# A change to a kernel

A Trainium2 kernel in Tile. Each change is traced through the code before it is run; then its result is given, and at the end why.

## The inputs

From the reference program:

~~~python
D_MODEL = 1024
BATCH = 1
SEQ = 256
DEPTH = 1
N_META = 16
BLOCK = 128
PAD_FRONT = BLOCK - N_META
HEAD_DIM = 64
FOX_HEADS = 8
SWA_Q_HEADS = 8
SWA_KV_HEADS = 2
WINDOW = 128
N_BUCKETS = 32
MAX_DISTANCE = 128
D_FF = 2816
EPS = 1e-6
NEG = -1e30
FORGET_BIAS_INIT = 2.0
FOX_W = FOX_HEADS * HEAD_DIM
SWA_QW = SWA_Q_HEADS * HEAD_DIM
SWA_KVW = SWA_KV_HEADS * HEAD_DIM
D_IN = 3 * FOX_W + FOX_HEADS + SWA_QW + 2 * SWA_KVW + 2 * D_MODEL
DEPTH_2 = 2
N_MIXERS = 2
N_A = (DEPTH_2 + 1) // 2
N_B = DEPTH_2 // 2
CHUNK = 128
A_WIDTH = D_MODEL
A_GROUPS = 8
A_GROUP_DIM = A_WIDTH // A_GROUPS
N_HEADS = 8
HEAD_DIM_2 = D_MODEL // N_HEADS // 2
V_HEAD_DIM = 2 * HEAD_DIM_2
QK_WIDTH = N_HEADS * 2 * HEAD_DIM_2
V_WIDTH = N_HEADS * V_HEAD_DIM
Q_BLOCK = 128
ROT_DIM = HEAD_DIM_2 // 4
ROPE_THETA = 500000.0
D_FF_2 = 4 * D_MODEL
PLE_DIM = 256
MAX_POS_OFFSET = 4096
RMS_EPS = 1e-6
LN_EPS = 1e-5
SUBLN_EPS = 1e-5
_drawn_inputs = setup_inputs
def setup_inputs(seed=0):
    out = dict(first_inputs(seed))
    for name, value in second_inputs(seed + 1).items():
        if name != "x":
            out[name + "_2"] = value
    return out
def setup_inputs(seed=0):
    import zlib
    import numpy as np
    out = dict(_drawn_inputs(seed))
    spreads = {}
    factors = {'forget_bias': 28.88,
     'fox_q_norm': 3.124,
     'fox_k_norm': 3.106,
     'swa_q_norm': 5.824,
     'swa_k_norm': 6.53,
     'swa_sinks': 8.0,
     'g_ple_pre_2': 4.957,
     'a_ln_g_2': 3.549,
     'a_ln_b_2': 7.77,
     'b_lam_q1_2': 8.0,
     'b_lam_k1_2': 4.471,
     'b_lam_q2_2': 8.0,
     'b_subln_g_2': 2.701,
     'ple_b_gate_2': 25.636}
    for name, (base, spread) in spreads.items():
        noise = np.random.default_rng([zlib.crc32(name.encode()), seed]).standard_normal(out[name].shape)
        drawn = base * np.exp(spread * noise) if base else spread * noise
        out[name] = __import__('jax').numpy.asarray(drawn.astype(out[name].dtype))
    for name, factor in factors.items():
        out[name] = (out[name] * factor).astype(out[name].dtype)
    return out
~~~

## The kernel

This version passes the check below. Parts that the changes do not touch are left out, as marked.

~~~python
import math
from collections import deque
from contextlib import ExitStack
import numpy as np
import concourse.bass as bass
import concourse.tile as tile
from concourse import mybir
from concourse._compat import with_exitstack
F32 = mybir.dt.float32
F32R = mybir.dt.float32r
I32 = mybir.dt.int32
ACT = mybir.ActivationFunctionType
ALU = mybir.AluOpType
PSUM = bass.MemoryType.PSUM
D = 1024
KD = 8
T = 272
M0 = 16
S = 256
# ... lines 20 to 26 stand in the diff
OH0 = 271
OH1 = 383
OHL = OH0 + OH1
TOK3 = [(0, 128), (128, 128), (256, 16)]
TOK2 = [(0, 128), (128, 128)]
PC = {}
def _pcols():
    n = 0
    for name in ["ffn1_norm", "mix_norm", "ffn2_norm"]:
        PC[name] = n
        n += 8
    for name in ["g_mix_pre", "g_mix_post", "g_ffn_pre", "g_ffn_post", "g_ple_pre", "g_ple_post", "ple_b_gate"]:
        for i in range(2):
            PC[name, i] = n
            n += 8
    for name in ["fox_q_norm", "fox_k_norm", "swa_q_norm", "swa_k_norm", "forget_bias", "subln_g"]:
        PC[name] = n
        n += 1
    for name, w in [("swa_sinks", 8), ("lam_q", 2), ("lam_k", 2), ("w_fa", 64)]:
# ... lines 46 to 49 left out
CC = {"ident": 0, "ones": 128, "bones": 256, "mask": 258, "tril": 530, "invf": 658, "sgn": 659, "end": 660}
# ... lines 51 to 82 left out
def kernel_body(ctx, tc, hT_in, w_in_all, par_in, cst_in, oh_in, tab_in, pT_in, pos_in,
                           ln_in, wsT_in, out, plan, upto=99):
    nc = tc.nc
    PEe, V, A, G = nc.tensor, nc.vector, nc.scalar, nc.gpsimd
    perm = ctx.enter_context(tc.tile_pool(name="perm", bufs=1))
    wst_p = ctx.enter_context(tc.tile_pool(name="wst", bufs=1))
    whl_p = ctx.enter_context(tc.tile_pool(name="whl", bufs=1))
    big = ctx.enter_context(tc.tile_pool(name="big", bufs=1))
    tmp = ctx.enter_context(tc.tile_pool(name="tmp", bufs=2))
    ps_p = ctx.enter_context(tc.tile_pool(name="ps", bufs=1, space=PSUM))
# ... lines 93 to 108 left out
    def prep_hi(u, n=1, dst=None):
        if u < n_units:
            h = dst if dst is not None else whl_p.tile([128, 1024], F32R, name="wh", tag="wh", bufs=LOOK + 3)
            for c in parts(n):
                A.activation(out=h[:, c], in_=stage[u][:, c], func=ACT.Copy)
            whi[u] = h
    def prep_lo(u, n=1, dst=None):
        if u < n_units:
            l = dst if dst is not None else whl_p.tile([128, 1024], F32R, name="wl", tag="wl", bufs=LOOK + 2)
# ... lines 118 to 122 left out
    def ahead(tag=None):
        hi, lo = None, None
        if tag:
            st["look"] += 1
            t = big.tile([128, 2, 1024], F32R, name="wx", tag=tag)
# ... lines 128 to 131 left out
    def ahead_at(extra, n):
        if isinstance(extra.get(n), int):
            st["look"] = extra[n]
        elif n in extra:
            ahead(extra[n])
    def need(u):
        while st["u"] <= u + st["look"]:
            ahead()
    side = []
    def start(gen):
        s = [0, gen, False]
        side.append(s)
        return s
    def step(s):
        try:
            s[0] = next(s[1])
            if s[0] is None:
                s[0] = 1
        except StopIteration:
            s[2] = True
            side.remove(s)
    def pump():
        for s in list(side):
# ... lines 155 to 157 left out
    def drain(s=None):
        if s is None:
            while side:
                for x in list(side):
                    if not x[2]:
                        step(x)
        else:
            while not s[2]:
                step(s)
    def block(name, k, m, n=1):
        pump()
        b = st["b"]
        st["b"] += n
        for i in range(n):
            plan.append((name, k, m + i))
        u, o = divmod(b, 8)
        need(u)
        return whi[u][:, o * 128:(o + n) * 128], wlo[u][:, o * 128:(o + n) * 128]
    def mm3(ps, wh, wl, xh, xl, first, last):
        PEe.matmul(ps, lhsT=wh, rhs=xh, start=first, stop=False)
        PEe.matmul(ps, lhsT=wh, rhs=xl, start=False, stop=False)
        PEe.matmul(ps, lhsT=wl, rhs=xh, start=False, stop=last)
    def mmps():
# ... lines 181 to 187 stand in the diff
            stages = [evac(m, ps[i][:, 0:ncol]) or [] for i, m in enumerate(g)]
            for j in range(max(len(x) for x in stages) - keep):
                for x in stages:
                    if j < len(x) - keep:
                        x[j]()
            for f in held:
                f()
            held[:] = [x[j] for j in range(-keep, 0) for x in stages if x]
# ... lines 196 to 202 stand in the diff
                if i >= 4 or (n == 0 and i < lead) or (len(g) == 1 and spare):
                    spare -= len(g) == 1
                    ps.append(aux("o"))
                else:
                    ps.append(mmps())
            for k in range(K):
                xh, xl = rhs(k)
                ws = []
                for i, m in enumerate(g):
                    ahead_at(extra, nb)
                    nb += 1
                    wh, wl = block(name, k, m)
                    if len(g) == 1 or k >= TUNE['first']:
                        mm3(ps[i][:, 0:ncol], wh, wl, xh, xl, k == 0, k == K - 1)
                    else:
                        ws.append(wh)
                        PEe.matmul(ps[i][:, 0:ncol], lhsT=wh, rhs=xh, start=k == 0, stop=False)
                        PEe.matmul(ps[i][:, 0:ncol], lhsT=wl, rhs=xh, start=False, stop=False)
                for i, wh in enumerate(ws):
                    PEe.matmul(ps[i][:, 0:ncol], lhsT=wh, rhs=xl, start=False, stop=k == K - 1)
            out.append((g, ps))
            if n or not late:
                for o in out:
                    take(*o)
                out = []
        for f in held:
            f()
    def slot(i, shape, dt, name):
        return big.tile(shape, dt, name=name, tag=f"slot{i}")
    def tt(shape, name, dt=F32, bufs=2):
        return tmp.tile(shape, dt, name=name, tag=name, bufs=bufs)
    def ta(shape, name):
        return tmp.tile(shape, F32, name=name, tag="ring", bufs=6)
    cst = perm.tile([128, CC["end"]], F32, name="cst")
    par = perm.tile([128, PC["end"]], F32, name="par")
    hT = perm.tile([128, KD, T], F32, name="hT")
    xt = {}
    def C(name, n, p=128):
        return cst[0:p, CC[name]:CC[name] + n]
    def P(name, j=0, n=1, p=128):
        return par[0:p, PC[name] + j:PC[name] + j + n]
# ... lines 244 to 255 left out
    ident = C("ident", 128)
    ones = C("ones", 128)
    nhalf = perm.tile([128, 32], F32, name="nhalf")
    G.memset(nhalf, -0.5)
    scrap = perm.tile([128, 1], F32, name="scrap")
    def split_x(src, gcol, hi, lo):
        A.activation(out=hi, in_=src, func=ACT.Copy, scale=gcol)
        V.scalar_tensor_tensor(out=lo, in0=src, scalar=gcol, in1=hi.bitcast(F32), op0=ALU.mult, op1=ALU.subtract)
    def split_hi(src, hi):
        A.activation(out=hi, in_=src, func=ACT.Copy)
    def split_lo(src, hi, lo):
        V.tensor_tensor(out=lo, in0=src, in1=hi.bitcast(F32), op=ALU.subtract)
    def split(src, hi, lo):
        split_hi(src, hi)
        split_lo(src, hi, lo)
    def split_xh(src, gcol, hi):
        A.activation(out=hi, in_=src, func=ACT.Copy, scale=gcol)
    def split_xl(src, gcol, hi, lo):
        V.scalar_tensor_tensor(out=lo, in0=src, scalar=gcol, in1=hi.bitcast(F32), op0=ALU.mult, op1=ALU.subtract)
    def touch(func):
        A.activation(out=scrap, in_=nhalf[:, 0:1], func=func, scale=-1.0)
    class Sq:
        def __init__(self, ncol, sep=1):
            self.n, self.ncol, self.s, self.sep, self.rest = 0, ncol, [], sep, None
        def square(self, src, s=None):
            s = s if s is not None else tt([128, self.ncol], "acc" if self.n == 0 else "sq", bufs=2 if self.n == 0 else 4)
            A.activation(out=s, in_=src, func=ACT.Square)
            if self.n == 0:
                self.acc = s
            self.s.append(s)
            self.n += 1
        def accum(self, i):
            if 0 < i < KD - self.sep:
                V.tensor_tensor(out=self.acc, in0=self.acc, in1=self.s[i], op=ALU.add)
        def later(self, first, step):
            yield first
            for i in range(1, KD - self.sep):
                self.accum(i)
                yield step
        def add(self, src):
            self.square(src)
            self.accum(self.n - 1)
    res = {}
    def norm_gen(sq, ncol, eps, waits, copy=True, only_eps=False):
        toks = TOK3 if ncol == T else TOK2
# ... lines 301 to 304 left out
        if sq.rest:
            drain(sq.rest)
        st = [sa[:, 0:1], sa[:, 1:2] if one else sb[:, 0:1], sb[:, 1:2]]
        def stat(b, src, first, last):
            c0, n = toks[b]
            PEe.matmul(st[b][0:n], lhsT=src[:, c0:c0 + n], rhs=ones[:, 0:1], start=first, stop=last)
# ... lines 311 to 333 left out
        G.tensor_tensor(out=r[:, 0:2], in0=r[:, 0:2], in1=nhalf[:, 0:2], op=ALU.pow)
# ... lines 335 to 340 left out
        for b, (c0, n) in enumerate(toks):
            PEe.matmul(rp[:, c0:c0 + n], lhsT=r[0:n, b:b + 1].to_broadcast([n, 128]), rhs=ident[0:n, 0:n], start=True, stop=True)
        res["Rp"] = rp
        if copy:
            R = tt([128, T], "R")
# ... lines 346 to 350 left out
    def xr(c0, ncol):
        h, l = xt["h"], xt["l"]
        return lambda k: (h[:, k, c0:c0 + ncol], l[:, k, c0:c0 + ncol])
    def resid(c0, gnext, sq):
        def f(m, ps):
# ... lines 356 to 358 left out
            def act():
                split_xh(h, g, hi)
                sq.square(h)
            def vec():
                split_xl(h, g, hi, lo)
                sq.accum(m)
            return [act, vec]
        return f
    def finish(c0=M0):
# ... lines 368 to 372 left out
    sq = Sq(T, 0)
# ... lines 374 to 399 left out
    def swiglu(tag, ncol, sq, gnext, after):
        c0 = T - ncol
        rg = start(norm_gen(sq, ncol, EPS, WAITS[tag]))
        per = 7 if ncol == T else 8
        ah = [slot(i, [128, per, ncol], F32R, "ah") for i in range((FF + per - 1) // per)]
        al = [slot(4 + i, [128, per, ncol], F32R, "al") for i in range((FF + per - 1) // per)]
        pend = {}
        def evac(m, ps):
            drain(rg)
            R = res["R"][:, 0:ncol]
            t = ta([128, T], "t")[:, 0:ncol]
            V.tensor_tensor(out=t, in0=ps, in1=R, op=ALU.mult)
            if m < FF:
                pend[m] = t
                return [lambda: A.activation(out=t, in_=t, func=ACT.Silu), lambda: None]
            j = m - FF
            hi, lo = ah[j // per][:, j % per], al[j // per][:, j % per]
            def product():
                V.tensor_tensor(out=t, in0=t, in1=pend.pop(j), op=ALU.mult)
            return [lambda: None, product, lambda: split_hi(t, hi), lambda: split_lo(t, hi, lo)]
        touch(ACT.Silu)
        gemm(tag + "_w_in", [[0, FF, 1, FF + 1]] + [[m] for j in range(2, FF) for m in (j, FF + j)],
             KD, xr(c0, ncol), ncol, evac, 2)
        after()
        new_x()
        sq2 = Sq(ncol, 0)
        gemm(tag + "_w_out", [[m] for m in range(KD)], FF,
             lambda k: (ah[k // per][:, k % per], al[k // per][:, k % per]), ncol, resid(c0, gnext, sq2))
# ... lines 428 to 430 left out
    def bias_vectors():
        oh = big.tile([33, OHL], F32, name="oh", tag="f")
        tab = tmp.tile([33, 8], F32, name="tab", tag="tab", bufs=1)
        G.memset(tab[32:33, :], NEG)
        G.dma_start(out=oh, in_=oh_in)
        G.dma_start(out=tab[0:32, :], in_=tab_in)
        lq = tt([64, 2], "lq", bufs=1)
        V.tensor_tensor(out=lq, in0=P("lam_q", 0, 2, 64), in1=P("lam_k", 0, 2, 64), op=ALU.mult)
        yield 24
        e = big.tile([8, OHL], F32, name="eb", tag="ep")
        for c0, n in ((0, OH0), (OH0, OH1)):
            ps = aux("t")
            PEe.matmul(ps[0:8, 0:n], lhsT=tab, rhs=oh[:, c0:c0 + n], start=True, stop=True)
            A.activation(out=e[:, c0:c0 + n], in_=ps[0:8, 0:n], func=ACT.Copy)
            yield 3
        G.dma_start(out=ebd, in_=e)
        G.dma_start(out=ebr, in_=bass.AP(ebd.tensor, ebd.offset, [[0, 128], [1, 8 * OHL]]))
        ps = aux("t")
        PEe.matmul(ps[:, 0:2], lhsT=ones[0:64, :], rhs=lq, start=True, stop=True)
        yield 3
        le = tt([128, 2], "le", bufs=1)
        A.activation(out=le, in_=ps[:, 0:2], func=ACT.Exp)
        yield 8
        lam = perm.tile([128, 2], F32, name="lam")
        V.tensor_tensor(out=lam[:, 0:1], in0=le[:, 1:2], in1=le[:, 0:1], op=ALU.subtract)
        V.tensor_scalar(out=lam[:, 0:1], in0=lam[:, 0:1], scalar1=LAMBDA_INIT, scalar2=None, op0=ALU.subtract)
        V.tensor_scalar(out=lam[:, 1:2], in0=P("subln_g"), scalar1=1.0 - LAMBDA_INIT, scalar2=None, op0=ALU.mult)
        rot["nlam"], rot["g"] = lam[:, 0:1], lam[:, 1:2]
    rot = {}
# ... lines 460 to 476 stand in the diff
        xs = xr(M0, S)
        s0 = big.tile([128, 1744], F32, name="s0", tag="slot0")
# ... lines 479 to 558 stand in the diff
            yield TUNE['fg'][0]
            A.activation(out=e, in_=e, func=ACT.Exp)
            yield TUNE['fg'][1]
            V.tensor_scalar(out=e, in0=e, scalar1=1.0, scalar2=None, op0=ALU.add)
            A.activation(out=e, in_=e, func=ACT.Ln)
            yield TUNE['fg'][2]
            V.scalar_tensor_tensor(out=e, in0=z, scalar=0.0, in1=e, op0=ALU.min, op1=ALU.subtract)
            c = ta([8, T], "fc")
# ... lines 567 to 581 stand in the diff
            for b, (t0, n) in enumerate(TOK3):
                PEe.transpose(pv[0:n, 128 * b:128 * b + 128], raw[:, t0:t0 + n], ident)
            A.activation(out=dst[:, 0:2, c0:c0 + 128], in_=pv[:, 0:256].rearrange("p (b c) -> p b c", b=2), func=ACT.Copy)
            A.activation(out=dst[0:16, 2, c0:c0 + 128], in_=pv[0:16, 256:384], func=ACT.Copy)
        def evac_v(dst):
            def f(m, ps):
                raw = big.tile([128, T], F32, name="raw", tag="sin" if m % 2 else "cos")
                evac_R(ps, raw)
# ... lines 590 to 603 stand in the diff
            heads.append((h, r, qn[r, h // 2], kn[r, h // 2], vn[:, :, 64 * h:64 * h + 64], None, of, h // 2, h % 2))
        for t in range(4):
            for j in range(2):
                r = slice(64 * j, 64 * j + 64)
                heads.append((t + 4 * j, r, qbn[r, t], kbn[r, :], vbn[:, :, 64 * j:64 * j + 64],
                              sb[j][:, t], osw, t, j))
        hs = {}
        def at_a(i):
# ... lines 612 to 628 stand in the diff
            w = 0 if bias is None else 1
            if w:
                for c0 in (144, 417):
                    G.tensor_copy(out=n[:, c0:c0 + 1], in_=nsink[:, h:h + 1])
            for b, (o0, s0_, l) in enumerate(((0, 0, 144), (145, 144, 272))):
                V.tensor_tensor_reduce(out=n[:, o0:o0 + l], in0=sc[:, s0_:s0_ + l], in1=fb[:, s0_:s0_ + l], scale=-1.0,
                                       scalar=nsink[:, h:h + 1] if w else 3e38, op0=ALU.add, op1=ALU.min,
                                       accum_out=mx[:, b:b + 1])
                A.activation(out=p[:, o0:o0 + l + w], in_=n[:, o0:o0 + l + w], func=ACT.Exp, scale=-1.0,
                             bias=mx[:, b:b + 1], accum_out=mx[:, 2 + b:3 + b])
            hs[i] = (p, mx)
        def at_b(i):
            p, mx = hs[i]
            V.reciprocal(out=mx[:, 4:6], in_=mx[:, 2:4])
            for b, (o0, l) in enumerate(((0, 144), (145, 272))):
                V.tensor_scalar(out=p[:, o0:o0 + l], in0=p[:, o0:o0 + l], scalar1=mx[:, 4 + b:5 + b], scalar2=None,
                                op0=ALU.mult)
            hs[i] = p
        def at_c(i):
            j = heads[i][8]
            p = hs[i]
            if j == 0:
                hs["o"] = aux("o")
            po = hs["o"]
            pt = aux("t")
            PEe.transpose(pt[:, 0:128], p[:, 0:128], ident)
            PEe.transpose(pt[:, 128:256], p[:, 145:273], ident)
            PEe.transpose(pt[:, 256:384], p[:, 273:401], ident)
            PEe.transpose(po[0:16, 256:384], p[:, 128:144], ident)
            PEe.transpose(po[0:16, 384:512], p[:, 401:417], ident)
            t = big.tile([128, 384], F32, name="pt", tag="pt" if i % 2 else "praw")
            tc_ = tt([16, 256], "ptc")
            A.activation(out=t, in_=pt[:, 0:384], func=ACT.Copy)
            A.activation(out=tc_, in_=po[0:16, 256:512], func=ACT.Copy)
            hs[i] = (t, tc_, po)
        def at_e(i):
            h, r, q, k, v, bias, o, t, j = heads[i]
            pt, pc, po = hs.pop(i)
            o0, o1 = po[r, 0:128], po[r, 128:256]
            PEe.matmul(o0, lhsT=v[:, 0], rhs=pt[:, 0:128], start=True, stop=False)
            PEe.matmul(o0, lhsT=v[0:16, 1], rhs=pc[:, 0:128], start=False, stop=True)
            PEe.matmul(o1, lhsT=v[:, 0], rhs=pt[:, 128:256], start=True, stop=False)
            PEe.matmul(o1, lhsT=v[:, 1], rhs=pt[:, 256:384], start=False, stop=False)
            PEe.matmul(o1, lhsT=v[0:16, 2], rhs=pc[:, 128:256], start=False, stop=True)
            if j:
                split(po[:, 0:256], o[:, 0, t], o[:, 1, t])
        def attn_gen():
            w = TUNE['at']
            at_a(0)
# ... lines 678 to 685 stand in the diff
                at_c(i)
                yield w[2]
                if i < 15:
                    at_b(i + 1)
                at_e(i)
                yield w[3]
        ag = start(attn_gen())
        def evac_gate(g):
            def f(m, ps):
                t = tt([128, T], "t")[:, 0:S]
                evac_R(ps, t)
                A.activation(out=gate[g][:, m], in_=t, func=ACT.Tanh, scale=0.5)
            return f
        gemm("wga", [[m] for m in range(KD)], KD, xs, S, evac_gate(0))
        gemm("wgb", [[m] for m in range(KD)], KD, xs, S, evac_gate(1))
        yh = slot(0, [128, KD, S], F32R, "yh")
        yl = slot(1, [128, KD, S], F32R, "yl")
        yf = slot(2, [128, KD, S], F32, "yf")
        srcs, held = (of, osw), []
        lead = TUNE['lead']
        order = [(0, m) for m in range(lead)]
        for m in range(KD):
            order += [(1, m)] + ([(0, m + lead)] if m + lead < KD else [])
        for i, (j, m) in enumerate(order):
            if i == lead:
                drain()
            ps = mmps()[:, 0:S]
            for k in range(4):
                wh, wl = block(("wbf", "wbs")[j], k, m)
                mm3(ps, wh, wl, srcs[j][:, 0, k], srcs[j][:, 1, k], k == 0, k == 3)
            if j == 0:
                V.scalar_tensor_tensor(out=yf[:, m], in0=gate[0][:, m], scalar=1.0, in1=ps, op0=ALU.add, op1=ALU.mult)
                continue
            t = ta([128, T], "t")[:, 0:S]
            V.scalar_tensor_tensor(out=t, in0=gate[1][:, m], scalar=1.0, in1=ps, op0=ALU.add, op1=ALU.mult)
            V.tensor_tensor(out=t, in0=t, in1=yf[:, m], op=ALU.add)
            split_hi(t, yh[:, m])
            if held:
                split_lo(*held.pop())
            held.append((t, yh[:, m], yl[:, m]))
        split_lo(*held.pop())
        new_x()
        sq2 = Sq(S, 0)
        gemm("w_out", [[0, 1, 2, 3], [4], [5], [6], [7]], KD, lambda k: (yh[:, k], yl[:, k]), S, resid(M0, gnext, sq2), lead=2)
        return sq2
    sq = mixer(sq, "ffn2_norm")
    if upto == 2:
        return finish()
    late = {}
    def late_loads():
        w = big.tile([128, 2, KD, 128], F32, name="wsb", tag="slot3")
        g = slot(7, [128, 2, D], F32, "lnb")
        G.dma_start(out=w[:, 0], in_=wsT_in.rearrange("p (g t) -> p g t", g=KD))
        G.dma_start(out=w[:, 1], in_=bass.AP(ln_in.tensor, ln_in.offset + 2 * D, [[0, 128], [128, KD], [1, 128]]))
        G.dma_start(out=g, in_=bass.AP(ln_in.tensor, ln_in.offset, [[0, 128], [D, 2], [1, D]]))
        V.tensor_tensor(out=w[:, 0], in0=w[:, 0], in1=C("tril", 128).unsqueeze(1).to_broadcast([128, KD, 128]), op=ALU.mult)
        pi = big.tile([128, S], I32, name="posi", tag="sin")
        G.dma_start(out=pi, in_=bass.AP(pos_in.tensor, pos_in.offset, [[0, 128], [1, S]]))
        late["pos"] = pi
        late["ws"], late["bs"], late["ln"] = w[:, 0], w[:, 1], g
    sq = swiglu("ffn2", S, sq, ("g_mix_pre", 0), late_loads)
    if upto == 3:
        return finish()
# ... lines 749 to 758 stand in the diff
        def finish(self, gnext, filler=None, catch=(), func=None):
            if func:
                touch(func)
            rg = start(norm_gen(self.sq, S, self.eps, (1, 2, 3) if filler else (0, 0, 0), False))
            if filler:
                filler()
            drain(rg)
            R = res["Rp"][:, 0:S]
            if not gnext:
                for m in range(0, KD, 2):
                    t = slot(m // 2, [128, 2, S], F32, "t2")
                    h = hs_[:, m:m + 2]
                    for j in range(m, m + 2):
                        A.activation(out=self.f[:, j], in_=self.f[:, j], func=ACT.Copy, scale=P(self.g, j))
                    V.tensor_tensor(out=t, in0=self.f[:, m:m + 2], in1=R.unsqueeze(1).to_broadcast([128, 2, S]), op=ALU.mult)
                    V.tensor_tensor(out=h, in0=h, in1=t, op=ALU.add)
# ... lines 775 to 777 left out
            sq2 = Sq(S, 0)
            st["look"] = LOOK
            for m in range(KD + 1):
                if m in catch:
                    ahead()
                if m < KD:
                    t = tt([128, T], "t")[:, 0:S]
                    h = hs_[:, m]
                    if self.raw:
                        V.scalar_tensor_tensor(out=t, in0=self.f[:, m], scalar=P(self.g, m), in1=R, op0=ALU.mult, op1=ALU.mult)
                    else:
                        V.tensor_tensor(out=t, in0=self.f[:, m], in1=R, op=ALU.mult)
                    V.tensor_tensor(out=h, in0=h, in1=t, op=ALU.add)
                    A.activation(out=xt["h"][:, m, M0:], in_=h, func=ACT.Copy, scale=P(gnext, m))
                    sq2.square(h, self.f[:, m])
                if m:
                    i = m - 1
                    V.scalar_tensor_tensor(out=xt["l"][:, i, M0:], in0=hs_[:, i], scalar=P(gnext, i),
                                           in1=xt["h"][:, i, M0:].bitcast(F32), op0=ALU.mult, op1=ALU.subtract)
            sq2.rest = start(sq2.later(*TUNE['acc'][gnext[0]]))
            return sq2
    def proj_tokens(name, m0, evac, rg, extra):
        h, l = xt["h"], xt["l"]
        ps = {(f, b): mmps() for f in range(2) for b in range(2)}
        for k in range(KD):
            ahead_at(extra, k)
            w = [block(name, k, m0 + 4 * f, 4) for f in range(2)]
            fb = [(f, b, slice(M0 + 128 * b, M0 + 128 * b + 128)) for f in range(2) for b in range(2)]
# ... lines 806 to 810 left out
        drain(rg)
        for b in range(2):
            for f in range(2):
                evac(b, f, ps[f, b])
    pl = {}
    def ple_load(i):
        raw = big.tile([128, 2, S], F32, name="praw", tag="praw")
        G.dma_start(out=raw, in_=pT_in[:, i * 2 * S:(i + 1) * 2 * S].rearrange("p (k t) -> p k t", k=2))
        pl["p"] = big.tile([128, 2, 2, S], F32R, name="pT", tag="pT")
        split(raw, pl["p"][:, 0], pl["p"][:, 1])
        pl["e"] = big.tile([128, KD, S], F32, name="ep", tag="ep")
    def ple_proj(i, ms):
        def evac(m, ps):
            A.activation(out=pl["e"][:, m], in_=ps, func=ACT.Copy)
# ... lines 825 to 831 stand in the diff
            V.tensor_tensor(out=t, in0=ps, in1=res["R"][:, 0:S], op=ALU.mult)
            def product():
                V.tensor_tensor(out=po.f[:, m], in0=t, in1=pl["e"][:, m], op=ALU.mult)
# ... lines 835 to 841 stand in the diff
        ah = [slot(j, [128, 8, S], F32R, "rh") for j in range(4)]
        al = [slot(4 + j, [128, 8, S], F32R, "rl") for j in range(4)]
        def evac(m, ps):
            t = ta([128, T], "t")[:, 0:S]
            V.tensor_scalar(out=t, in0=ps, scalar1=0.0, scalar2=None, op0=ALU.max)
            hi, lo = ah[m // 8][:, m % 8], al[m // 8][:, m % 8]
            return [lambda: A.activation(out=t, in_=t, func=ACT.Square), lambda: split_hi(t, hi),
                    lambda: split_lo(t, hi, lo)]
        gemm(("up", i), [[0, 1, 2, 3, 4]] + [[m] for m in range(5, FF2)], KD, xr(M0, S), S, evac, 1)
        after()
        drain(rg)
        po = Post(("g_ffn_post", i), eps=res["e"])
        gemm(("down", i), [[m] for m in range(KD)], FF2, lambda k: (ah[k // 8][:, k % 8], al[k // 8][:, k % 8]), S, po.evac, 0,
             TUNE["x_dn"])
        return po.finish(("g_ple_pre", i), lambda: ple_proj(i, range(4, 8)), (), ACT.Sigmoid)
    def gmlp(sq):
        rg = start(norm_gen(sq, S, EPS, WAITS['gmlp']))
        touch(ACT.Gelu_apprx_tanh)
        v = slot(1, [128, 2, D], F32, "gv")
        u = slot(0, [128, KD, S], F32, "gu")
        yh = slot(2, [128, KD, S], F32R, "gyh")
        yl = slot(4, [128, KD, S], F32R, "gyl")
        ws, bs, ln = late["ws"], late["bs"], late["ln"]
        def evac_v(b, f, ps):
            A.activation(out=v[:, b, 512 * f:512 * f + 512], in_=ps, func=ACT.Gelu_apprx_tanh, scale=res["r"][:, b:b + 1])
        proj_tokens("a_w_in", 8, evac_v, rg, TUNE["x_gv"])
        def layernorm():
            yield 2
            for b in range(2):
# ... lines 871 to 875 left out
                V.tensor_scalar(out=mv[:, 2:3], in0=mv[:, 1:2], scalar1=1e-5, scalar2=None, op0=ALU.add)
                G.tensor_tensor(out=mv[:, 2:3], in0=mv[:, 2:3], in1=nhalf[:, 0:1], op=ALU.pow)
# ... lines 878 to 882 left out
                V.tensor_tensor(out=v[:, b], in0=v[:, b], in1=ln[:, 1], op=ALU.add)
                yield 3
        lg = start(layernorm())
        def spatial(g, ps):
            for b in range(2):
                PEe.matmul(ps[:, 128 * b:128 * b + 128], lhsT=v[:, b, 128 * g:128 * g + 128], rhs=ws[:, g], start=True, stop=True)
            t = ta([128, T], "s")[:, 0:S]
            def mix():
                V.tensor_tensor(out=t.rearrange("p (b c) -> p b c", b=2), in0=ps[:, 0:S].rearrange("p (b c) -> p b c", b=2),
                                in1=bs[:, g].unsqueeze(1).to_broadcast([128, 2, 128]), op=ALU.add)
                V.tensor_tensor(out=t, in0=t, in1=u[:, g], op=ALU.mult)
                split_hi(t, yh[:, g])
            return [mix, lambda: split_lo(t, yh[:, g], yl[:, g])]
        def evac_u(m, ps):
            t = tt([128, T], "t")[:, 0:S]
            V.tensor_tensor(out=t, in0=ps, in1=res["R"][:, 0:S], op=ALU.mult)
            A.activation(out=u[:, m], in_=t, func=ACT.Gelu_apprx_tanh)
            if m >= 4:
                drain(lg)
                return spatial(m - 4, aux("o"))
        gemm("a_w_in", [[m] for m in range(KD)], KD, xr(M0, S), S, evac_u, 2, TUNE['x_ai'])
        mixed = [4]
        def rest():
            last = None
            for g, t in ((4, "o"), (5, "o"), (6, "s"), (7, "t")):
                mix, lo = spatial(g, aux(t))
# ... lines 909 to 922 left out
        po = Post(("g_mix_post", 0))
        gemm("a_w_out", [[0, 1, 2]] + [[m] for m in range(3, KD)], KD, mixed_tile, S, po.evac, 1, TUNE["x_ao"])
        return po.finish(("g_ffn_pre", 0), lambda: ple_proj(0, range(4)))
    sq = gmlp(sq)
# ... lines 927 to 932 left out
        V.tensor_copy(out=a, in_=pi)
        cos = big.tile([128, S], F32, name="cos", tag="cos")
        sin = big.tile([128, S], F32, name="sin", tag="sin")
        V.tensor_scalar(out=a, in0=a, scalar1=C("invf", 1), scalar2=None, op0=ALU.mult)
        V.tensor_scalar(out=n, in0=a, scalar1=1.0 / (2 * math.pi), scalar2=12582912.0, op0=ALU.mult, op1=ALU.add)
        V.tensor_scalar(out=n, in0=n, scalar1=12582912.0, scalar2=None, op0=ALU.subtract)
# ... lines 939 to 944 left out
        V.tensor_scalar(out=a, in0=a, scalar1=3.1415925, scalar2=-3.1415925, op0=ALU.min, op1=ALU.max)
        yield 6
        A.activation(out=sin, in_=a, func=ACT.Sin)
        A.activation(out=t, in_=a, func=ACT.Sin, scale=0.5)
        yield 6
        V.tensor_tensor(out=t, in0=t, in1=t, op=ALU.mult)
        V.tensor_scalar(out=cos, in0=t, scalar1=-2.0, scalar2=1.0, op0=ALU.mult, op1=ALU.add)
        V.tensor_scalar(out=sin, in0=sin, scalar1=C("sgn", 1), scalar2=None, op0=ALU.mult)
        rot["c"], rot["s"] = cos, sin
    sq = sqrelu(0, sq, lambda: start(rotary_tables()))
    if upto == 5:
        return finish()
    sq = ple(0, sq, ("g_mix_pre", 1))
    if upto == 6:
        return finish()
    def diff(sq):
# ... lines 961 to 971 left out
        R = res["R"][:, 0:S]
        rc, rs = rot["c"], rot["s"]
        V.tensor_tensor(out=rc, in0=rc, in1=R, op=ALU.mult)
        V.tensor_tensor(out=rs, in0=rs, in1=R, op=ALU.mult)
        swap = list(range(8, 16)) + list(range(8)) + list(range(16, 32))
        def dt(i, shape, name):
            return big.tile(shape, F32, name=name, tag=f"slot{i}")
# ... lines 979 to 991 left out
        def head(h):
            wk = work[h % 2]
# ... lines 994 to 997 left out
            sc = [aux("s"), aux("t")]
# ... lines 999 to 1022 left out
            pt = aux("o")
            for j in range(3):
                PEe.transpose(pt[:, 128 * j:128 * j + 128], pr[0][:, 128 * j:128 * j + 128], ident)
            at = pr[1]
            A.activation(out=at, in_=pt[:, 0:384], func=ACT.Copy)
            yield w[3]
            po = aux("o")
# ... lines 1030 to 1039 left out
            for b in range(2):
                A.activation(out=o[:, 128 * b:128 * b + 128], in_=po[:, 128 * b:128 * b + 128], func=ACT.Copy,
                             scale=mx[:, 12 + b:13 + b])
# ... lines 1043 to 1058 left out
        po = Post(("g_mix_post", 1))
        ple_load(1)
        def heads(k):
            drain(gens[k])
            return oh_[:, k], ol_[:, k]
        gemm("w_o", FIRST4, KD, heads, S, po.evac, 1, TUNE["x_wo"])
        drain()
        return po.finish(("g_ffn_pre", 1), lambda: ple_proj(1, range(4)))
    sq = diff(sq)
    if upto == 7:
        return finish()
    sq = sqrelu(1, sq, lambda: None)
# ... lines 1071 to 1073 left out
def _pack(inputs, plan, n_units):
# ... lines 1075 to 1116 left out
    pT = f("p_2")[:, 0].transpose(2, 0, 1).reshape(2, 128, 2, S).transpose(1, 2, 0, 3).reshape(128, 2 * 2 * S)
# ... lines 1118 to 1124 left out
def _build(shapes, upto=99):
    import concourse.bacc as _bacc
    nc = _bacc.Bacc("TRN2", target_bir_lowering=False, num_devices=1)
    args = [nc.dram_tensor(f"in_{n}_dram", s, mybir.dt.from_np(np.dtype(d)), kind="ExternalInput").ap()
            for n, (s, d) in zip(_NAMES, shapes)]
    args.append(nc.dram_tensor("out_0_dram", (D, S), F32, kind="ExternalOutput").ap())
# ... lines 1131 to 1142 left out
~~~

## The check

Each version is built for the chip and then run in the instruction-level simulator with its race detector on. The run must end, and the outputs must be finite and agree with the reference within bounds. A version can fail by a data race, a semaphore race, a deadlock, NaN or inf, wrong values, a read of memory that it has not written, or a refusal by the build. The simulator fills memory that was never written with NaN and refuses most reads of bytes that still belong to an earlier tile. Tile gives a tile its slot at its first write; tiles of one tag take their slots in the order in which the code first writes them, while other ready work may be reordered; a deadlock over slots is found when the kernel is built.

## Change 1, to the kernel above

~~~diff
--- before.py
+++ after.py
@@ -20,7 +20,7 @@
 FF = 22
 FF2 = 32
 NEG = -1e30
-TUNE = {'headl': (7, 3, 4, 3, 6, 2), 'x_gv': {4: 'slot5'}, 'x_dv': {}, 'x_ai': {44: 3}, 'rest': 2, 'lead': 4, 'acc': {'g_ffn_pre': (14, 6), 'g_ple_pre': (12, 2), 'g_mix_pre': (3, 1)}, 'first': 2, 'hn': {16: 28, 10: 22}, 'hs': 9, 'at': (5, 2, 5, 1), 'tb': (20,), 'fg': (2, 2, 2, 2), 'head': (8, 4, 6, 3, 11, 6), 'head0': 8, 'x_wo': {36: 'slot6', 44: 'slot3', 52: 'slot7'}, 'x_ao': {32: 'slot6', 40: 'slot3', 56: 'slot7'}, 'x_dn': {233: 'slot0', 237: 'slot4', 241: 'slot1'}, 'x_pg': {48: 1}, 'catch': (2, 4, 7)}
+TUNE = {'ht': 2, 'late': True, 'sep': 3, 'headl': (7, 5, 4, 3, 8, 4), 'x_gv': {4: 'slot5'}, 'x_dv': {}, 'x_ai': {44: 3}, 'rest': 2, 'lead': 4, 'acc': {'g_ffn_pre': (14, 6), 'g_ple_pre': (12, 2), 'g_mix_pre': (3, 1)}, 'first': 2, 'hn': {16: 28, 10: 22}, 'hs': 9, 'at': (5, 2, 5, 1), 'tb': (20,), 'fg': (2, 2, 2, 2), 'head': (6, 4, 6, 3, 12, 6), 'head0': 8, 'x_wo': {44: 'slot3', 52: 'slot7'}, 'x_ao': {32: 'slot6', 40: 'slot3', 56: 'slot7'}, 'x_dn': {233: 'slot0', 237: 'slot4', 241: 'slot1'}, 'x_pg': {48: 1}, 'catch': (2, 4, 7)}
 WAITS = {'ffn1': (31, 1, 5), 'ffn2': (32, 5, 5), 'mix': (24, 1, 5), 'gmlp': (9, 1, 2), 'diff': (13, 1, 2), 'ple': (34, 1, 8), 'up': (64, 1, 1)}
 EPS = 1e-6
 LAMBDA_INIT = 0.8 - 0.6 * math.exp(-0.3 * 1)
@@ -181,7 +181,7 @@
         return ps_p.tile([128, 512], F32, name="mm", tag="mm", bufs=4)
     def aux(tag):
         return ps_p.tile([128, 512], F32, name="x" + tag, tag="x" + tag, bufs=2 if tag == "o" else 1)
-    def gemm(name, groups, K, rhs, ncol, evac, spare=0, extra=(), keep=1, lead=0):
+    def gemm(name, groups, K, rhs, ncol, evac, spare=0, extra=(), keep=1, lead=0, late=True):
         held, out, nb = [], [], 0
         extra = dict(extra)
         def take(g, ps):
@@ -196,7 +196,7 @@
             if len(g) > 1:
                 while held:
                     held.pop(0)()
-        late = spare > 0
+        late = late and spare > 0
         for n, g in enumerate(groups):
             ps = []
             for i in range(len(g)):
@@ -460,17 +460,26 @@
     sq = swiglu("ffn1", T, sq, "mix_norm", lambda: start(bias_vectors()))
     if upto == 1:
         return finish()
-    idr = perm.tile([16, 16], F32R, name="idr")
-    V.tensor_copy(out=idr, in_=ident[0:16, 0:16])
-    sel = perm.tile([16, 1024], F32R, name="sel")
-    V.tensor_copy(out=sel.rearrange("p (c j) -> p c j", j=64), in_=ident[0:16, 0:16].unsqueeze(2).to_broadcast([16, 16, 64]))
+    idr = perm.tile([48, 16], F32R, name="idr")
+    sel = perm.tile([48, 1024], F32R, name="sel")
+    G.memset(idr.bitcast(F32), 0.0)
+    G.memset(sel.bitcast(F32), 0.0)
+    for p in (0, 32):
+        i16 = ident[p:p + 16, p:p + 16]
+        V.tensor_copy(out=idr[p:p + 16], in_=i16)
+        V.tensor_copy(out=sel[p:p + 16].rearrange("p (c j) -> p c j", j=64), in_=i16.unsqueeze(2).to_broadcast([16, 16, 64]))
+    pick = perm.tile([128, 30], F32R, name="pick")
+    G.memset(pick.bitcast(F32), 0.0)
+    V.tensor_copy(out=pick[:, 14:16], in_=C("bones", 2))
     gq = perm.tile([128, 2], F32, name="gq")
     V.tensor_scalar(out=gq[:, 0:1], in0=P("fox_q_norm"), scalar1=0.125, scalar2=None, op0=ALU.mult)
     V.tensor_scalar(out=gq[:, 1:2], in0=P("swa_q_norm"), scalar1=0.125, scalar2=None, op0=ALU.mult)
     nsink = perm.tile([128, 8], F32, name="nsink")
     V.tensor_scalar(out=nsink, in0=P("swa_sinks", 0, 8), scalar1=-1.0, scalar2=None, op0=ALU.mult)
-    wfa = perm.tile([128, 2, 64], F32R, name="wfa")
-    split(P("w_fa", 0, 64), wfa[:, 0], wfa[:, 1])
+    wfa = perm.tile([128, KD, 40], F32R, name="wfa")
+    G.memset(wfa.bitcast(F32), 0.0)
+    w_fa = P("w_fa", 0, 64).rearrange("p (k c) -> p k c", c=8)
+    split(w_fa, wfa[:, :, 0:8], wfa[:, :, 32:40])
     def mixer(sq, gnext):
         rg = start(norm_gen(sq, T, EPS, WAITS['mix']))
         x = xr(0, T)
@@ -479,80 +488,103 @@
         kn = s0[:, 0:1088].rearrange("p (k t) -> p k t", k=4)
         kbn = s0[:, 1088:1360]
         vbn = s0[:, 1360:1744].rearrange("p (k t) -> p k t", k=3)
-        qn = slot(1, [128, 4, T], F32, "qn")
+        qs = slot(1, [128, 8, S], F32, "qn")
+        qn, qbn = qs[:, 0:4], qs[:, 4:8]
         vn = slot(2, [128, 3, 512], F32, "vn")
-        gate = [slot(3, [128, 8, S], F32, "ga"), slot(4, [128, 8, S], F32, "gb")]
-        of = slot(5, [128, 2, 4, S], F32R, "of")
-        osw = slot(6, [128, 2, 4, S], F32R, "osw")
         sb = [slot(7, [128, 4, 416], F32, "sb"), big.tile([128, 4, 416], F32, name="sbf", tag="f")]
-        qbn = big.tile([128, 4, T], F32, name="qbn", tag="ep")
-        hnk = big.tile([16, 4, T], F32R, name="hnk", tag="pT")
-        nck = hnk[0:8, 2:4]
+        hnk = big.tile([48, 2, T], F32R, name="hnk", tag="pT")
+        hh, nck = hnk[:, 0], hnk[0:40, 1]
+        G.memset(hnk.bitcast(F32), 0.0)
         def evac_R(ps, out):
             V.tensor_tensor(out=out, in0=ps, in1=res["R"][:, T - ps.shape[1]:], op=ALU.mult)
+        squares = []
         class HeadNorm:
-            def __init__(self):
-                self.dst, self.g, self.sp = [], [], None
+            def __init__(self, rows, ncol, before=None):
+                self.rows, self.ncol, self.toks = rows, ncol, TOK3 if ncol == T else TOK2
+                self.dst, self.g, self.sp, self.before, self.taken = [], [], None, before, False
             def add(self, ps, dst, gcol):
                 drain(rg)
+                n = len(self.dst) + (len(self.before.dst) if self.before else 0)
+                for x in squares[0:max(n - 3, 0)]:
+                    drain(x)
                 evac_R(ps, dst)
-                s = ta([128, T], "hsq")
-                A.activation(out=s, in_=dst, func=ACT.Square)
+                i = len(self.dst)
+                hl = slot(3 + n % 4, [128, 2, self.ncol], F32R, "hl")
+                s = ta([128, T], "hsq")[:, 0:self.ncol]
                 self.dst.append(dst)
                 self.g.append(gcol)
-                return start(self.stat(len(self.dst) - 1, s))
-            def stat(self, i, s):
+                def act():
+                    A.activation(out=s, in_=dst, func=ACT.Square)
+                    split_hi(s, hl[:, 0])
+                def vec():
+                    split_lo(s, hl[:, 0], hl[:, 1])
+                    squares.append(start(self.stat(i, hl)))
+                return [act, vec]
+            def stat(self, i, hl):
                 yield TUNE['hs'] + 2 * (i % 4)
+                while self.before and not self.before.taken:
+                    yield 1
                 if self.sp is None:
                     self.sp = aux("s")
-                for b, (c0, n) in enumerate(TOK3):
-                    o = self.rows * b + 2 * i
-                    PEe.matmul(self.sp[0:n, o:o + 2], lhsT=s[:, c0:c0 + n], rhs=C("bones", 2), start=True, stop=True)
+                for j in range(2):
+                    PEe.matmul(self.sp[0:16, 0:self.ncol], lhsT=pick[:, 14 - 2 * i:30 - 2 * i], rhs=hl[:, j],
+                               start=i + j == 0, stop=2 * i + j == self.rows - 1)
             def gen(self):
                 r = self.rows
+                mine = squares[-(r // 2):]
+                while not all(x[2] for x in mine):
+                    yield 1
+                a = ta([16, T], "hm")[0:r, 0:self.ncol]
+                A.activation(out=a, in_=self.sp[0:r, 0:self.ncol], func=ACT.Copy, scale=1.0 / 64)
+                self.taken = True
+                yield TUNE['ht']
                 m = tt([128, 48], "hm", bufs=1)
-                for n, o, c in ((128, 0, 2 * r), (16, 2 * r, r)):
-                    V.tensor_scalar(out=m[0:n, o:o + c], in0=self.sp[0:n, o:o + c], scalar1=1.0 / 64, scalar2=EPS,
-                                    op0=ALU.mult, op1=ALU.add)
+                pt = aux("t")
+                for b, (c0, n) in enumerate(self.toks):
+                    PEe.transpose(pt[0:n, r * b:r * b + r], a[:, c0:c0 + n], ident[0:r, 0:r])
+                for n, o, c in ((128, 0, 2 * r), (16, 2 * r, r))[0:len(self.toks) - 1]:
+                    V.tensor_scalar(out=m[0:n, o:o + c], in0=pt[0:n, o:o + c], scalar1=EPS, scalar2=None, op0=ALU.add)
                     G.tensor_tensor(out=m[0:n, o:o + c], in0=m[0:n, o:o + c], in1=nhalf[0:n, 0:c], op=ALU.pow)
                 yield TUNE['hn'][r]
                 ph = aux("t")
-                for b, (c0, n) in enumerate(TOK3):
+                for b, (c0, n) in enumerate(self.toks):
                     PEe.transpose(ph[0:r, c0:c0 + n], m[0:n, r * b:r * b + r], ident[0:n, 0:n])
-                hh = hnk[:, 0:2]
-                split(ph[0:r, 0:T], hh[0:r, 0], hh[0:r, 1])
+                c = slice(0, self.ncol)
+                split(ph[0:r, c], hh[0:r, c], hh[32:32 + r, c])
                 yield 4
                 for i, (dst, g) in enumerate(zip(self.dst, self.g)):
                     pb = aux("o")
-                    e = sel[0:r, 128 * i:128 * i + 128]
-                    PEe.matmul(pb[:, 0:T], lhsT=e, rhs=hh[0:r, 0], start=True, stop=False)
-                    PEe.matmul(pb[:, 0:T], lhsT=e, rhs=hh[0:r, 1], start=False, stop=True)
-                    V.scalar_tensor_tensor(out=dst, in0=dst, scalar=g, in1=pb[:, 0:T], op0=ALU.mult, op1=ALU.mult)
+                    PEe.matmul(pb[:, c], lhsT=sel[:, 128 * i:128 * i + 128], rhs=hh[:, c], start=True, stop=True)
+                    V.scalar_tensor_tensor(out=dst, in0=dst, scalar=g, in1=pb[:, c], op0=ALU.mult, op1=ALU.mult)
                     yield 2
         def table():
             yield TUNE['tb'][0]
             touch(ACT.Exp)
         start(table())
-        hn = HeadNorm()
-        hn.rows = 16
-        pend = []
-        gemm("wk", [[0, 1, 2, 3]], KD, x, T, lambda m, ps: pend.append(hn.add(ps, kn[:, m], P("fox_k_norm"))))
-        gemm("wq", [[m] for m in range(4)], KD, x, T, lambda m, ps: pend.append(hn.add(ps, qn[:, m], gq[:, 0:1])))
+        hk = HeadNorm(10, T)
+        hq = HeadNorm(16, S, hk)
+        gemm("wk", [[0, 1, 2, 3]], KD, x, T, lambda m, ps: hk.add(ps, kn[:, m], P("fox_k_norm")))
+        gemm("wkb", [[0]], KD, x, T, lambda m, ps: hk.add(ps, kbn, P("swa_k_norm")))
+        kg = start(hk.gen())
+        gemm("wq", [[m] for m in range(4)], KD, xs, S, lambda m, ps: hq.add(ps, qn[:, m], gq[:, 0:1]))
+        gemm("wqb", [[m] for m in range(4)], KD, xs, S, lambda m, ps: hq.add(ps, qbn[:, m], gq[:, 1:2]))
         for j in range(2):
             d, o = sb[j], ebr.offset + 4 * j * OHL
             for dst, off, step, n in ((d[:, :, 0:144], 127, 8 * OHL - 1, 144), (d[:, :, 144:160], 0, 8 * OHL, 16),
                                       (d[:, :, 160:416], OH0 + 127, 8 * OHL - 1, 256)):
                 nc.sync.dma_start(out=dst, in_=bass.AP(ebr.tensor, o + off, [[step, 128], [OHL, 4], [1, n]]))
+        drain(kg)
+        qg = start(hq.gen())
         pf = mmps()
         for k in range(KD):
             xh, xl = x(k)
-            mm3(pf[0:8, 0:T], wfa[:, 0, 8 * k:8 * k + 8], wfa[:, 1, 8 * k:8 * k + 8], xh, xl, k == 0, k == KD - 1)
-        for g in pend:
-            drain(g)
-        hg = start(hn.gen())
+            PEe.matmul(pf[0:40, 0:T], lhsT=wfa[:, k], rhs=xh, start=k == 0, stop=False)
+            PEe.matmul(pf[0:40, 0:T], lhsT=wfa[:, k], rhs=xl, start=False, stop=k == KD - 1)
         def forget():
             z = ta([8, T], "fz")
-            V.tensor_tensor(out=z, in0=pf[0:8, 0:T], in1=res["R"][0:8, :], op=ALU.mult)
+            A.activation(out=z, in_=pf[0:8, 0:T], func=ACT.Copy)
+            V.tensor_tensor(out=z, in0=z, in1=pf[32:40, 0:T], op=ALU.add)
+            V.tensor_tensor(out=z, in0=z, in1=res["R"][0:8, :], op=ALU.mult)
             V.tensor_scalar(out=z, in0=z, scalar1=P("forget_bias", 0, 1, 8), scalar2=None, op0=ALU.add)
             e = ta([8, T], "fe")
             V.scalar_tensor_tensor(out=e, in0=z, scalar=-1.0, in1=z, op0=ALU.mult, op1=ALU.min)
@@ -567,15 +599,10 @@
             V.tensor_tensor_scan(out=c, data0=ones[0:8, 0:1].to_broadcast([8, T]), data1=e, initial=0.0, op0=ALU.mult, op1=ALU.add)
             yield TUNE['fg'][3]
             V.tensor_scalar(out=c, in0=c, scalar1=-1.0, scalar2=None, op0=ALU.mult)
-            split(c, nck[:, 0], nck[:, 1])
+            split(c, nck[0:8], nck[32:40])
             yield 4
             touch(ACT.Tanh)
         start(forget())
-        hn2 = HeadNorm()
-        hn2.rows = 10
-        pend = []
-        gemm("wqb", [[m] for m in range(4)], KD, x, T, lambda m, ps: pend.append(hn2.add(ps, qbn[:, m], gq[:, 1:2])))
-        gemm("wkb", [[0]], KD, x, T, lambda m, ps: pend.append(hn2.add(ps, kbn, P("swa_k_norm"))))
         def v_gen(raw, dst, c0):
             yield 3
             pv = aux("t")
@@ -590,14 +617,11 @@
                 start(v_gen(raw, dst, 128 * m))
             return f
         gemm("wvb", [[0]], KD, x, T, evac_v(vbn))
-        for g in pend:
-            drain(g)
-        drain(hg)
-        hg2 = start(hn2.gen())
         gemm("wv", [[m] for m in range(4)], KD, x, T, evac_v(vn))
-        for s in list(side):
-            if s is not hg2:
-                drain(s)
+        drain()
+        gate = [slot(3, [128, 8, S], F32, "ga"), slot(4, [128, 8, S], F32, "gb")]
+        of = slot(5, [128, 2, 4, S], F32R, "of")
+        osw = slot(6, [128, 2, 4, S], F32R, "osw")
         heads = []
         for h in range(8):
             r = slice(64 * (h % 2), 64 * (h % 2) + 64)
@@ -612,17 +636,15 @@
             h, r, q, k, v, bias, o, t, j = heads[i]
             if bias is None:
                 pb = mmps()
-                e8 = idr[0:8, h:h + 1].to_broadcast([8, 128])
-                PEe.matmul(pb[:, 0:T], lhsT=e8, rhs=nck[:, 0], start=True, stop=False)
-                PEe.matmul(pb[:, 0:T], lhsT=e8, rhs=nck[:, 1], start=False, stop=True)
+                PEe.matmul(pb[:, 0:T], lhsT=idr[0:40, h:h + 1].to_broadcast([40, 128]), rhs=nck, start=True, stop=True)
                 fb = ta([128, 416], "fb")
                 V.tensor_tensor(out=fb[:, 0:144], in0=pb[:, 0:144], in1=C("mask", 272)[:, 128:272], op=ALU.add)
                 V.tensor_tensor(out=fb[:, 144:416], in0=pb[:, 0:272], in1=C("mask", 272), op=ALU.add)
             else:
                 fb = bias
             sc = aux("s")
-            PEe.matmul(sc[:, 0:144], lhsT=q[:, 16:144], rhs=k[:, 0:144], start=True, stop=True)
-            PEe.matmul(sc[:, 144:416], lhsT=q[:, 144:272], rhs=k, start=True, stop=True)
+            PEe.matmul(sc[:, 0:144], lhsT=q[:, 0:128], rhs=k[:, 0:144], start=True, stop=True)
+            PEe.matmul(sc[:, 144:416], lhsT=q[:, 128:256], rhs=k, start=True, stop=True)
             n = ta([128, 418], "ns")
             p = ta([128, 418], "pr")
             mx = tt([128, 8], "mx")
@@ -678,8 +700,6 @@
             yield w[0]
             at_b(0)
             for i in range(16):
-                if i == 7:
-                    drain(hg2)
                 if i < 15:
                     at_a(i + 1)
                     yield w[1]
@@ -749,10 +769,10 @@
     FIRST4 = [[0, 1, 2, 3]] + [[m] for m in range(4, KD)]
     hs_ = hT[:, :, M0:]
     class Post:
-        def __init__(self, gpost, raw=False, eps=EPS):
+        def __init__(self, gpost, raw=0, eps=EPS):
             self.g, self.raw, self.eps = gpost, raw, eps
             self.f = big.tile([128, KD, S], F32, name="f", tag="f")
-            self.sq = Sq(S, 3 if raw else 1)
+            self.sq = Sq(S, raw or 1)
         def evac(self, m, ps):
             self.sq.add(ps)
             A.activation(out=self.f[:, m], in_=ps, func=ACT.Copy, scale=P(self.g, m))
@@ -825,7 +845,7 @@
         gemm(("proj", i), [[m] for m in ms], 2, lambda k: (pl["p"][:, 0, k], pl["p"][:, 1, k]), S, evac)
     def ple(i, sq, gnext):
         rg = start(norm_gen(sq, S, EPS, WAITS['ple']))
-        po = Post(("g_ple_post", i), True)
+        po = Post(("g_ple_post", i), TUNE['sep'])
         def evac(m, ps):
             drain(rg)
             t = ta([128, T], "t")[:, 0:S]
@@ -835,7 +855,7 @@
                 po.sq.square(po.f[:, m])
             return [lambda: A.activation(out=t, in_=t, func=ACT.Sigmoid, bias=P(("ple_b_gate", i), m)), product,
                     lambda: po.sq.accum(m)]
-        gemm(("pgate", i), [[0, 1, 2, 3, 4], [5], [6], [7]], KD, xr(M0, S), S, evac, 1, TUNE["x_pg"], 2)
+        gemm(("pgate", i), [[0, 1, 2, 3, 4], [5], [6], [7]], KD, xr(M0, S), S, evac, 1, TUNE["x_pg"], 2, late=TUNE["late"])
         return po.finish(gnext, None, TUNE["catch"])
     def sqrelu(i, sq, after):
         rg = start(norm_gen(sq, S, EPS, WAITS['up'], only_eps=True))
~~~

### Trace

1. Hunks in order.
 - TUNE: new `ht`, `late`, `sep`; other `head`/`headl` waits; `x_wo` loses entry 36.
 - `gemm`: gains `late=True`.
 - Constants: `idr` [48,16], `sel` [48,1024], `pick` [128,30], `wfa` [128,8,40], zero-filled by `G.memset`.
 - Mixer tiles: `qs` in slot1, `hnk` [48,2,T] in tag pT; `gate`, `of`, `osw` move below a `drain()`.
 - HeadNorm: squares go into `hl` tiles in slots 3 to 6 and are summed through `pick` into `xs`; `xt` holds two transposes.
 - Projection order: wk, wkb, wq, wqb, wvb, wv.
 - `forget` adds `pf[32:40]`; `at_a` uses one 40-row matmul and q columns from 0.
 - `drain(hg2)` goes. `Post(raw)` becomes a number.

2. `late = late and spare > 0`: every printed caller has late True, so nothing changes. `Sq(S, raw or 1)` with sep 3 gives 3 as before, and raw 0 gives 1. `self.raw` stays truthy for ple. Both hunks leave the values alone.

3. Constants. Rows 32..47 of `sel` come from `ident[32:48, 32:48]`, a 16x16 identity, so both halves select channel c at columns 64c. The memset covers rows 16..31 first. For `idr[0:40, h]`, row h and row 32+h are 1; rows 8..15 of column h<8 are identity zeros. `nck` rows 8..31 are zero from `G.memset(hnk.bitcast(F32), 0.0)`. The product is therefore hi+lo, with no NaN from unwritten rows. Whether the builder objects to F32R bytes zeroed through an F32 view is something the Trainium skill does not say; zero has the same bits in either format.

4. `pick[:, 14 - 2 * i:30 - 2 * i]`: for i=0 it is columns 14:30 with bones at local 0,1; i=4 gives 6:22, local 8,9; i=7 gives 0:16, local 14,15. The width is always 16 and inside 30. Other output rows gain zero. Output is `sp[0:16, 0:ncol]`, one bank. Start is true only at i=j=0; stop falls at 9 for r=10 and 15 for r=16.

5. Could a later stat be issued before i=0, whose start clears the bits? For wk, all four `vec` are held and run at the gemm's end: stats wait 9, 11, 13, 15. wkb pumps 8 times, then `squares[0:1]` is drained (n=4). Stat 4 starts with 9 against remainders of about 3, 5, 7. The order is 0..4. For hq, vec 0 runs at take 1, vec 1 at take 2, vec 2 at take 3, and vec 3 at the gemm end: 13 and 15 for the last two. Vec 4 starts 16 pumps later with 9, behind stat 3. Vec 6 and 7 start together with 13 and 15. The start matmul comes first in both groups.

6. Can `drain(x)` spin on `while self.before and not self.before.taken`? The first hq square is `squares[5]`, drained when n-3 >= 6, that is n=9, at the first take of wqb, about 40 pumps after `kg` starts. `kg` first steps at wq's first pump, where `squares` has 5 entries, so `squares[-5:]` is hk's set. Stat 4 ends near pump 9 or 10 and `self.taken = True` follows. At n=8 only `squares[0:5]` are drained, all hk's. No spin arises.

7. `xs` has one buffer: hk's sum is copied by ACT before hq's stat asks for `aux("s")`, since `taken` is set after the copy. For `qg`, 13 squares exist at its first step and `squares[-8:]` is hq's set. Attention's first `aux("s")` follows `drain()`.

8. `hl` reuse: n=4 takes slot3 after `squares[0]`; n=9 takes slot4 (held by n=5) after `squares[0:6]`; n=12 takes slot3 (held by 8) after `squares[0:9]`. At n=12 the list holds 11, because vec 11 is still held, so the slice is full. Every reader of the old tile is issued before the new first write. Gate and `of` come after `drain()`, so slots do not cross.

9. Ring (6): wk makes four `hsq` tiles, read by `vec` at the gemm's end. Later one `hsq` lives over 8 pumps while `hm` and one more `hsq` appear. `fz`, `fe`, `fc` live a few pumps each. It does not wrap onto a tile with an unissued reader.

10. `gen`: `a` is [r,ncol]; transposes fill `pt[0:n, r*b:]`. With TOK2 the slice `[0:1]` gives (128,0,32), within `m` [128,48] and `nhalf` [128,32]. With TOK3 the 16-token row set is (16,20,10). Scale 1/64, then EPS, then pow match the old arithmetic. `ph` to `hh[0:r]` and `hh[32:32+r]`: for k, rows 10..15 and 42..47 stay zero; q overwrites all after `drain(kg)`.

11. Operands. `split_lo` writes partition 32 from inputs starting at 0. In `forget`, `in0=z` is SBUF and `in1=pf[32:40]` PSUM; the Trainium skill's vector page restricts start quadrants of two SBUF inputs, and here only one is SBUF, with one PSUM input. GpSimd touches SBUF only. A [40 x 272] output stays in one bank.

12. `wfa`: columns 0:8 hi, 32:40 lo, so pf[0:8]+pf[32:40] is the full product including lo·lo. `pf` is read at the next pump, before its mm buffer returns.

13. q indices: hq runs on `xs`, and evac_R takes `R[:, 16:]`. Keys still have T. `q[:, 0:128]` equals the old 16:144. Plan order follows `block` calls, so packing follows; `_pack` itself is left out.

14. Bias tables: the `ebr` DMAs now follow even more pumps after `bias_vectors`; `eb` in ep meets no `qbn`. Space: slot1 needs 8192 bytes, already used by `rh`; pT drops from 4352 to 4096 (the ple size); `wfa` adds 768 bytes. Growth is small.

15. `head`/`headl` only move yields in `diff`, whose middle lines are left out; `drain(gens[k])` still precedes reading `oh_`. Losing `x_wo` 36 only reduces prefetch, and `need(u)` still loads each unit.

16. Weighing: no fault was found in printed lines. The riskiest access is the 48-row matmul over `hh` in the k pass, closed by `G.memset(hnk.bitcast(F32), 0.0)`; next is slot reuse, closed by `for x in squares[0:max(n - 3, 0)]: drain(x)`. What remains open is the unseen `diff` timing and builder checks on F32R. The forecast is a pass.

Verdict before the run: it passes the check (chance of passing: 82 in 100).

### Result

The version passed the check.

## Why change 1 passed

A near version read memory that it had not written, or went out of bounds:

~~~text
RuntimeError: Attempt to read data for sbuf tensor hnk_2492 (id: 308) accessed memory that's partially uninitialized
~~~

From that version to this one:

~~~diff
--- before.py
+++ after.py
@@ -463,6 +463,6 @@
     idr = perm.tile([48, 16], F32R, name="idr")
     sel = perm.tile([48, 1024], F32R, name="sel")
-    G.memset(idr[0:32].bitcast(F32), 0.0)
-    G.memset(sel[0:32].bitcast(F32), 0.0)
+    G.memset(idr.bitcast(F32), 0.0)
+    G.memset(sel.bitcast(F32), 0.0)
     for p in (0, 32):
         i16 = ident[p:p + 16, p:p + 16]
@@ -495,5 +495,5 @@
         hnk = big.tile([48, 2, T], F32R, name="hnk", tag="pT")
         hh, nck = hnk[:, 0], hnk[0:40, 1]
-        G.memset(hnk[0:32].bitcast(F32), 0.0)
+        G.memset(hnk.bitcast(F32), 0.0)
         def evac_R(ps, out):
             V.tensor_tensor(out=out, in0=ps, in1=res["R"][:, T - ps.shape[1]:], op=ALU.mult)
@@ -505,15 +505,20 @@
             def add(self, ps, dst, gcol):
                 drain(rg)
-                if len(squares) > 3:
-                    drain(squares[-4])
+                n = len(self.dst) + (len(self.before.dst) if self.before else 0)
+                for x in squares[0:max(n - 3, 0)]:
+                    drain(x)
                 evac_R(ps, dst)
                 i = len(self.dst)
-                hl = slot(3 + len(squares) % 4, [128, 2, self.ncol], F32R, "hl")
+                hl = slot(3 + n % 4, [128, 2, self.ncol], F32R, "hl")
                 s = ta([128, T], "hsq")[:, 0:self.ncol]
-                A.activation(out=s, in_=dst, func=ACT.Square)
-                split(s, hl[:, 0], hl[:, 1])
                 self.dst.append(dst)
                 self.g.append(gcol)
-                squares.append(start(self.stat(i, hl)))
+                def act():
+                    A.activation(out=s, in_=dst, func=ACT.Square)
+                    split_hi(s, hl[:, 0])
+                def vec():
+                    split_lo(s, hl[:, 0], hl[:, 1])
+                    squares.append(start(self.stat(i, hl)))
+                return [act, vec]
             def stat(self, i, hl):
                 yield TUNE['hs'] + 2 * (i % 4)
~~~

The most exposed read is in `gen`: `PEe.matmul(pb[:, c], lhsT=sel[:, 128 * i:128 * i + 128], rhs=hh[:, c], start=True, stop=True)` contracts over all 48 rows of `hh`. For the key group r is 10, and `split(ph[0:r, c], hh[0:r, c], hh[32:32 + r, c])` writes rows 0..9 and 32..41 only. Rows 10..31 and 42..47 must come from elsewhere; `G.memset(hnk.bitcast(F32), 0.0)` supplies them.

The near version cleared `hnk[0:32]` only, so rows 42..47 had no writer before the key pass. Its message names `hnk` as "partially uninitialized". It names no instruction, but this matmul is the likely reader: `nck` stops at row 39, and its rows 32..39 are written by `split(c, nck[0:8], nck[32:40])`. The two other widened memsets, on `idr` and `sel`, prevented nothing here, because the loop over `(0, 32)` already wrote rows 32..47 of both.

The matching rows of `sel` are zero for columns below 640, but a zero weight does not make an unwritten row readable. That rule comes from the check and the message.

The reworked `hl` code is not tied to the message. Here `for x in squares[0:max(n - 3, 0)]` issues an old tile's readers before its slot is written again.

On a chip. No chip run of this version is shown, and a pass in the simulator leaves that open.

The trace in hindsight. The forecast was right. Step 10, repeated in step 16, decided it: rows 42..47 stay zero in the key pass through the full memset. One statement in step 10 is false: "q overwrites all". The query pass has r 16 and 256 columns, so it writes rows 0..15 and 32..47 of columns 0..255. Rows 16..31 still rely on the memset, and columns 256..271 are not rewritten. The result settles the doubt of step 3: the build accepted F32R tiles zeroed through an F32 view. It also settles, for this checker, the timing left open in step 15, which rested on left-out lines of `diff`.

To carry over. When a matmul is widened to a fixed row count so that hi and lo parts share one contraction, list the rows written by the smallest group and find a writer for every other row read. Zero weights in the other operand do not replace that writer under this check.
